# A change to a kernel

A Trainium2 kernel in raw Bass for eight cores. Each change is traced through the code before it is run; then its result is given, and at the end why.

## The inputs

From the reference program:

~~~python
D_MODEL = 1024
BATCH = 8
SEQ = 2048
DEPTH = 1
DEC_BATCH = 128
DEC_SEQ = 1
PAST_LEN = 16384
PAGE_SIZE = 128
D_CONV = D_MODEL
CONV_WIDTH = 31
D_POOL = D_MODEL
POOL_WINDOWS = (2, 4, 8, 16)
POOL_GROUPS = len(POOL_WINDOWS)
POOL_GW = D_POOL // POOL_GROUPS
POOL_MAX = 16
D_FF = ((8 * D_MODEL // 3 + 127) // 128) * 128
N_MOD = 9
D_IN = 2 * D_CONV + D_POOL + 2 * D_MODEL
DN_ALPHA = (2.0 * DEPTH) ** 0.25
DN_BETA = (8.0 * DEPTH) ** -0.25
FFN_RES = 0.5
LN_EPS = 1e-5
kernel_name = "gated_conv_pool_macaron_decoder_step"
def setup_inputs(seed: int = 0) -> dict:
    key = jax.random.key(seed)
    ks = jax.random.split(key, 32)
    f32 = jnp.float32
    def nrm(k, shape, scale):
        return jax.random.normal(k, shape, f32) * scale
    def gain(k, shape):
        return 1.0 + 0.05 * jax.random.normal(k, shape, f32)
    L = DEPTH
    return {
        "x_prompt": nrm(ks[0], (BATCH, SEQ, D_MODEL), 1.0),
        "x_sample": nrm(ks[1], (DEC_BATCH, DEC_SEQ, D_MODEL), 1.0),
        "state_conv": nrm(ks[2], (L, DEC_BATCH, CONV_WIDTH - 1, D_CONV), 0.5),
        "state_pool": nrm(ks[3], (L, DEC_BATCH, POOL_MAX - 1, D_POOL), 1.0),
        "c_prompt": nrm(ks[4], (BATCH, D_MODEL), 1.0),
        "c_sample": nrm(ks[5], (DEC_BATCH, D_MODEL), 1.0),
        "w_ada": nrm(ks[6], (L, D_MODEL, N_MOD * D_MODEL), 0.5 * D_MODEL ** -0.5),
        "b_ada": nrm(ks[7], (L, N_MOD * D_MODEL), 0.01),
        "ffn1_w_in": nrm(ks[8], (L, D_MODEL, 2 * D_FF), D_MODEL ** -0.5),
        "ffn1_w_out": nrm(ks[9], (L, D_FF, D_MODEL), DN_BETA * D_FF ** -0.5),
        "ln1_g": gain(ks[10], (L, D_MODEL)),
        "ln1_b": nrm(ks[11], (L, D_MODEL), 0.02),
        "w_in": nrm(ks[12], (L, D_MODEL, D_IN), D_MODEL ** -0.5),
        "conv_w": nrm(ks[13], (L, CONV_WIDTH, D_CONV), CONV_WIDTH ** -0.5),
        "conv_b": nrm(ks[14], (L, D_CONV), 0.02),
        "conv_ln_g": gain(ks[15], (L, D_CONV)),
        "conv_ln_b": nrm(ks[16], (L, D_CONV), 0.02),
        "w_conv_out": nrm(ks[17], (L, D_CONV, D_MODEL), D_CONV ** -0.5),
        "pool_w": nrm(ks[18], (L, POOL_GROUPS, POOL_GW, POOL_GW), POOL_GW ** -0.5),
        "pool_scale": 1.0 + 0.1 * jax.random.normal(ks[19], (L, D_POOL), f32),
        "w_pool_out": nrm(ks[20], (L, D_POOL, D_MODEL), D_POOL ** -0.5),
        "w_out": nrm(ks[21], (L, D_MODEL, D_MODEL), DN_BETA * D_MODEL ** -0.5),
        "ln2_g": gain(ks[22], (L, D_MODEL)),
        "ln2_b": nrm(ks[23], (L, D_MODEL), 0.02),
        "ffn2_w_in": nrm(ks[24], (L, D_MODEL, 2 * D_FF), D_MODEL ** -0.5),
        "ffn2_w_out": nrm(ks[25], (L, D_FF, D_MODEL), DN_BETA * D_FF ** -0.5),
        "ln3_g": gain(ks[26], (L, D_MODEL)),
        "ln3_b": nrm(ks[27], (L, D_MODEL), 0.02),
    }
~~~

## The kernel

This version passes the check below. Parts that the changes do not touch are left out, as marked.

~~~python
import numpy as np
from contextlib import ExitStack
import concourse.bass as bass
import concourse.mybir as mybir
from concourse.bass_utils import run_bass_kernel_spmd
F32 = mybir.dt.float32
BF16 = mybir.dt.bfloat16
AF = mybir.ActivationFunctionType
ALU = mybir.AluOpType
AX = mybir.AxisListType
D = 1024
KC = 8
DFF = 2816
FC = 22
NP = 1024
SW = 16
# ... lines 17 to 23 left out
NM = 256
# ... lines 25 to 29 left out
NTOEP = 7
# ... lines 31 to 38 left out
        self.tiles = [(c, nb) for c in range(0, w, nb)]
        self.nt = len(self.tiles)
        self.s = w > NP
GA = Grp("a", 1044, 348)
GB = Grp("b", 1024, 512)
# ... lines 44 to 50 left out
    def mark(self, *keys, step=1):
        self.n += step
        for k in keys:
            self.at[k] = self.n
        return self.sem, step
    def wait_ge(self, e, key):
        v = self.known.get(key, 0) if not self.known else self.known[key]
        if self.met.get(id(e), 0) < v:
            self.met[id(e)] = v
            e.wait_ge(self.sem, v)
# ... lines 61 to 63 left out
def emit(tables):
# ... lines 65 to 93 left out
    y_d = {"a": dout("y_a", [KC, 128, NP + SW]), "b": dout("y_b", [KC, 128, NP])}
# ... lines 95 to 105 left out
    with es:
        def sb(name, shape, dt=F32):
            return es.enter_context(nc.sbuf_tensor(name, list(shape), dt))
        ones_bf = sb("ones_bf", [128, 128], BF16)
# ... lines 110 to 122 left out
        VB = sb("VB", [128, KC * GA.W])
        VS = sb("VS", [128, NG * (GHAL + NM)], BF16)
# ... lines 125 to 127 left out
        mean_sb = sb("mean_sb", [128, GA.W])
        rstd_sb = sb("rstd_sb", [128, GA.W])
# ... lines 130 to 141 left out
        ps = es.enter_context(nc.psum_tensor("ps", [128, 8, 512], F32))
# ... lines 143 to 150 left out
        tst = VS[:, 0:7 * 1152].rearrange("p (s n) -> p s n", n=1152)
        conv = VB[:, 0:8192].rearrange("p (g n) -> p g n", n=NM)
# ... lines 153 to 156 left out
        XV = VB[:, :].rearrange("p (c n) -> p c n", n=GA.W)
        hpre = R[:, 14616:14616 + 8352].rearrange("p (c n) -> p c n", n=GA.W)
        shb = cin[:, :, :].rearrange("p c t -> p (c t)").bitcast(BF16)[:, 0:KC * 17].rearrange("p (c t) -> p c t", t=17)
        pre = [XS[:, i, :] for i in range(3)] + [mean_sb[:, :], rstd_sb[:, :]] + [
            R[:, 8352 + 2088 * i:8352 + 2088 * i + 2088].bitcast(F32) for i in range(3)]
        s1, s2 = mean_sb[:, 0:512], rstd_sb[:, 0:512]
        cms, crs = mean_sb[:, 512:512 + NM], rstd_sb[:, 512:512 + NM]
        rflat = ring[:, :, :].rearrange("p s n -> p (s n)")
        hflat = h_t["a"][:, :, :].rearrange("p c n -> p (c n)")
        tsqv = VS[:, 2816:2816 + KC * 192].rearrange("p (c n) -> p c n", n=192)
        kn = lambda a, n: a.rearrange("p (k n) -> p k n", n=n)
        mslot = [poolw[:, :, :, :].rearrange("p a b n -> p (a b n)").bitcast(F32), mean_sb[:, 0:NP], rstd_sb[:, 0:NP]]
# ... lines 169 to 177 left out
        class Quad:
            def __init__(self, g, hh, tbufs, other, xb, yb, cb):
# ... lines 180 to 182 left out
                self.hh, self.xb, self.yb, self.cb = hh, xb, yb, cb
                H, W = self.H, 2 * self.H
                self.W = W
                self.b11, self.b12 = hh[:, 0:4, 0:H], hh[:, 0:4, H:W]
                self.b21, self.b22 = hh[:, 4:8, 0:H], hh[:, 4:8, H:W]
                self.t1, self.t2, self.t4 = [kn(a[:, 0:4 * H], H) for a in tbufs]
                self.t3 = self.b12
                self.first = other[:, 6:8, :].rearrange("p c n -> p (c n)").bitcast(F32)
            def bank(self, banks):
                return ps[:, banks[0]:banks[0] + self.nh, 0:self.w]
# ... lines 193 to 197 left out
        Q1 = Quad(GB, h_t["b"], [xs_bf[:, 4176:6224], xs_bf[:, 0:2048], xs_bf[:, 2048:4096]], h_t["a"], ([0], [1]), [2], [3])
        QA = Quad(GA, h_t["a"], thirds(xs_bf), h_t["b"], ([0, 1], [2, 3]), [6, 7], [4, 5])
        QB = Quad(GB, h_t["b"], thirds(VS), h_t["a"], ([0], [1]), [2], [3])
        def wblock(v):
            return v[:, 0:4, 0:256], v[:, 4:8, 0:256], v[:, 0:4, 256:512], v[:, 4:8, 256:512]
        def chunk(base, g, c):
            return base[:, c * g.W:(c + 1) * g.W]
        def hp(c):
            return hpre[:, c, :]
        def pb(b, g):
            return ps[:, 3 * b:3 * b + g.nt, 0:g.NB]
        def pbs(b):
            return ps[:, 3 * b + 2, 328:344]
        def P3(ap, g):
            return ap.rearrange("p (t n) -> p t n", n=g.NB)
        def bank(b, g):
            return [(ps[:, 3 * b + i, 0:n], c0, n) for i, (c0, n) in enumerate(g.tiles)]
# ... lines 215 to 218 left out
        def pv(name, c):
            i = PV[name] * 8 + c
            return pT[:, i:i + 1]
        def pooled(g, c):
            return pool3[:, c * g.W:(c + 1) * g.W]
        def lnsum(g, i, r0, n):
            hh = h_t[g.name]
            return hh[:, 2 + 2 * i:4 + 2 * i, :].rearrange("p c n -> p (c n)").bitcast(F32)[:, r0:r0 + n]
        def m1_of(g, oc):
            return R[:, 8352 + oc * 2088:8352 + oc * 2088 + 2 * g.W].bitcast(F32) if oc < 5 else chunk(VB, g, oc)
        def pieces(b, g, c0, c1):
            out = []
            while c0 < c1:
                t, o = divmod(c0, g.NB)
                n = min(c1 - c0, g.NB - o)
                out.append((ps[:, 3 * b + t, o:o + n], c0, n))
                c0 += n
# ... lines 236 to 239 left out
        def fold_dst(n):
            return mean_sb[:, 0:1024].bitcast(BF16)[:, (n % 4) * 512:(n % 4) * 512 + 512]
# ... lines 242 to 244 left out
                  ("mb", "b", 5): 16, ("mb", "a", 1): 17}
        def paced(st, u):
            return u < 2 or u % 2 == 0 or st != "f2a" and u == FC - 1
        MID_FOLDS = [(), (), (0,), (3,), (6,), (9,), (12,), (15,)]
        FOLDS = [(), (), (1, 2), (4, 5), (7, 8), (10, 11), (13, 14), ()]
        GATE = {2: 0.5 / ALPHA, 5: 0.5 / ALPHA, 8: 0.5 / ALPHA}
# ... lines 251 to 256 stand in the diff
        def signal(name):
            if name not in signals:
                signals[name] = Signal(es.enter_context(nc.semaphore(name)), tables.get(name, {}))
            return signals[name]
        P = signal("pe_acc")
        A = signal("act_out")
        V = signal("dve_out")
        def DM(name):
            return signal("d_" + name)
# ... lines 266 to 280 left out
        def mod_wait(e, *ms):
            for m, c in ms:
                V.wait_ge(e, ("mod", (8 * m + c) // 4))
        class Steps:
            def __init__(self):
                self.gens = []
            def add(self, g):
                self.gens.append(g)
            def step(self, n=1):
                for _ in range(n):
                    while self.gens:
                        try:
                            next(self.gens[0])
                            break
                        except StopIteration:
                            self.gens.pop(0)
            def drain(self):
                while self.gens:
                    self.step()
        def tensor_program(e):
            bg = Steps()
            held = {}
            def take(banks, sig, key):
                for b in banks:
                    if b in held:
                        held[b][0].wait_ge(e, held[b][1])
                    held[b] = (sig, key)
            def take_group(b, g, sig, key):
                take(range(3 * b, 3 * b + g.nt), sig, key)
            def mmk(outs, lt, rt, k, nk):
                ins = None
                for o, c0, n in outs:
                    ins = e.matmul(o, lt, rt[:, c0:c0 + n], start=(k == 0), stop=(k == nk - 1))
                return ins
            def ada(i, w=None, direct=None):
                key = ("ada", i)
                if direct is None:
# ... lines 318 to 323 left out
                A.wait_ge(e, "cT")
                bk = 6 + i % 2
                take([bk], V, ("mod", i))
                ins = None
                for m in range(4):
                    for k in range(KC):
# ... lines 330 to 344 stand in the diff
                yield
                for k in range(KC + 2):
                    yield
            def early(j, i0, i1):
                key = ("f1a", j // 2)
                v = wv(key, KC, 512)
                for b in range(2):
# ... lines 352 to 354 left out
                    ins = None
                    for k in range(i0, i1):
# ... lines 357 to 359 left out
                        ins = mmk(bank(b, GA), v[:, k, o:o + 128], hp(k), k, KC)
                    if i1 == KC:
                        ins.then_inc(*P.mark(("early", j, b)))
            def shift_bias():
                take([6], V, "shift1")
                for j in range(4):
                    key = ("f1a", j // 2)
                    v = wv(key, KC, 512)
                    for b in range(2):
# ... lines 369 to 371 left out
                        for k in range(KC):
                            ins = e.matmul(ps[:, 6, i * 17:(i + 1) * 17], v[:, k, o:o + 128], shb[:, k, :],
                                           start=(k == 0), stop=(k == KC - 1))
                    if j % 2:
                        ins.then_inc(*P.mark(("shift", j // 2), ("lo", key), ("hi", key)))
            def ffn_in(g, st, ln, hook, b0=0):
                hh = h_t[g.name]
                for blk in range(b0, FC // 2):
                    key = (st, blk)
                    v = wv(key, KC, 512)
                    for jj in range(2):
                        j = 2 * blk + jj
                        for b in range(2):
                            take_group(b, g, *((A, ("z", st, j)), (V, ("hid", st, j)))[b])
                            o = b * 256 + jj * 128
                            for k in range(KC):
# ... lines 388 to 391 left out
                                ins = mmk(bank(b, g), v[:, k, o:o + 128], hh[:, k, :], k, KC)
                                if k == 3 and jj and b:
                                    ins.then_inc(*P.mark(("lo", key)))
                            ins.then_inc(*P.mark(("gu", st, j, b), *([("hi", key)] if jj and b else [])))
                        hook(j)
            def winograd(g, q, st, ln, hook):
                def prod(u, n, banks, left, right, start):
                    jj = u % 2
                    ins = None
                    for k in range(4):
                        for i, b in enumerate(banks):
                            ins = e.matmul(ps[:, b, 0:q.w], left[:, k, jj * 128:(jj + 1) * 128], right[:, k, i * q.w:(i + 1) * q.w],
# ... lines 404 to 407 left out
                    ins.then_inc(*P.mark(("p", st, u, n), *more))
                def quarters(u):
                    return wblock(wv((st, u // 2), KC, 512))
                def p1(u):
# ... lines 412 to 415 left out
                    take(q.xb[u % 2], V, ("m1", st, u))
                    prod(u, 1, q.xb[u % 2], quarters(u)[0], q.b11, True)
                def p2(u):
# ... lines 419 to 422 left out
                    take(q.cb, V, ("c11", st, u))
# ... lines 424 to 432 left out
                def p5(u):
                    V.wait_ge(e, ("S", st, u // 2, 1))
                    V.wait_ge(e, ("T", st, 1))
                    take(q.yb, V, ("c12", st, u))
                    prod(u, 5, q.yb, wsum[st][(u // 2 + 1) % 2][1], q.t1, True)
                def p6(u):
# ... lines 439 to 441 left out
                    prod(u, 6, q.xb[u % 2], wsum[st][(u // 2 + 1) % 2][2], q.t2, False)
# ... lines 443 to 481 left out
            def ffn_out(g, st, fin, hook, mid=None):
                for oc in range(KC):
# ... lines 484 to 486 left out
                    for k in range(FC):
# ... lines 488 to 493 left out
                        ins = mmk(bank(oc % 2, g), v[:, k, :], hid(g, k), k, FC)
                        if k == 10:
                            ins.then_inc(*P.mark(("lo", key)))
                    ins.then_inc(*P.mark(("o", st, oc), ("hi", key)))
                    hook(oc)
            def fold_step(n):
# ... lines 500 to 504 left out
                take([6 + c % 2], A, ("fold", n))
                e.matmul(ps[:, 6 + c % 2, :], poolw[:, gi, 0, ic * 128:(ic + 1) * 128], src[:, 2 * gi, :],
                         start=True, stop=False)
                e.matmul(ps[:, 6 + c % 2, :], poolw[:, gi, 1, ic * 128:(ic + 1) * 128], src[:, 2 * gi + 1, :],
                         start=False, stop=True).then_inc(*P.mark(("fold", n)))
            def conv_unit(st, u):
                take([6 + u % 2], A, ("csq", st, 2 * u + 1))
                for t in range(2):
# ... lines 513 to 516 left out
                    for d in range(ND):
                        ins = e.matmul(ps[:, 6 + u % 2, t * NM:(t + 1) * NM], toep[gi % NTOEP][:, d * 128:(d + 1) * 128],
                                       GP[:, gi, GHAL - d:GHAL - d + NM], start=(d == 0), stop=(d == ND - 1))
                ins.then_inc(*P.mark(("conv", st, u)))
            def conv_ln(st):
                V.wait_ge(e, ("cacc", st))
                DM("s_v").wait_ge(e, 0)
                take([6], V, ("cvar", st))
                for t in range(2):
                    ins = e.matmul(ps[:, 6, :], bones[:, :], scb[:, t].rearrange("p a n -> p (a n)"),
                                   start=(t == 0), stop=(t == 1))
                ins.then_inc(*P.mark(("cst", st)))
# ... lines 529 to 531 left out
            def sample_conv():
                yield
                V.wait_ge(e, "sbf")
                take([7], V, "sst")
                for c in range(KC):
                    ins = e.matmul(ps[:, 7, 0:32], ones_bf[:, :], sbf[:, c].rearrange("p a n -> p (a n)"),
                                   start=(c == 0), stop=(c == KC - 1))
                ins.then_inc(*P.mark("sst"))
                yield
                yield
            def proj(key, b, g, cc, rhs, before=None, order=None, done=(), free=False):
                v = wv(key, KC, 512)
                order = list(range(KC)) if order is None else list(order)
                for n, k in enumerate(order):
                    wsig(key, k // 4).wait_ge(e, key)
                    if before is not None:
                        before(k)
                    ins = mmk(bank(b, g), v[:, k, cc * 128:(cc + 1) * 128], rhs(k), n, KC)
                    if free and k == 3 and n < KC - 1:
                        ins.then_inc(*P.mark(("lo", key)))
                ins.then_inc(*P.mark(*done, *([("hi", key)] if free else []), *([("lo", key)] if free and order[-1] == 3 else [])))
            def gated(st, g, w_g0, ykey, name, rhs, before, order):
                hh = h_t[g.name]
                for half in range(2):
                    gk, yk = (st, "g%d" % (w_g0 + half)), (st, ykey, half)
                    for cc in range(4):
                        oc = half * 4 + cc
                        take_group(0, g, A, ("tanh", st, name, oc))
                        proj(gk, 0, g, cc, lambda k: hh[:, k, :], done=[("ga", st, name, oc)], free=cc == 3)
# ... lines 561 to 567 left out
            def mixer(st, g, ln):
                hh = h_t[g.name]
                hr = lambda k: hh[:, k, :]
# ... lines 571 to 580 left out
                bg.drain()
                for i, c in enumerate(UORD):
# ... lines 583 to 601 left out
                bg.drain()
                gated(st, g, 6, "co", "a", lambda c: chunk(VS, g, c), silu_ready, None)
                for oc in range(KC):
                    take_group(oc % 2, g, V, ("v", st, oc))
                    proj((st, "o", oc // 4), oc % 2, g, oc % 4, lambda c: pooled(g, c),
                         (lambda c: V.wait_ge(e, ("mg", st, c))) if oc == 0 else None, None, [("o", st, oc)], oc % 4 == 3)
            def tail(g, st, fin):
                n = TPARTS[2][1]
# ... lines 610 to 626 stand in the diff
                            V.wait_ge(e, ("hid", fin, k))
                            ins = e.matmul(ps[:, bk, 0:rn], v[:, k, :], hid(g, k)[:, r0:r0 + rn],
                                           start=(k == 0), stop=(k == FC - 1))
# ... lines 630 to 639 stand in the diff
            early(0, 0, 4)
            ada(3)
            early(0, 4, 8)
            early(1, 0, 8)
            early(2, 0, 8)
            ada(0, direct=VS[:, 0:SLOT])
            ada(1, direct=VS[:, SLOT:2 * SLOT])
# ... lines 647 to 650 left out
            bg.add(ln_stats(GA, "1a", GA.tiles))
            winograd(GB, Q1, "f1b", "0b", lambda u: bg.step(1) if paced("f1b", u) else None)
            bg.drain()
# ... lines 654 to 659 left out
            ffn_out(GB, "o1b", "f1b", hook_o1b, mid_o1b)
            bg.add(ln_stats(GB, "1b", GB.tiles))
            mixer("ma", GA, "1a")
            bg.add(ln_stats(GA, "2a", GA.tiles))
            mixer("mb", GB, "1b")
            bg.add(ln_stats(GB, "2b", GB.tiles, 4))
# ... lines 666 to 669 left out
            bg.drain()
            ffn_out(GA, "o2a", "f2a", lambda oc: None)
            bg.add(ln_stats(GA, "3a", GA.tiles))
            winograd(GB, QB, "f2b", "2b", lambda u: bg.step(1) if paced("f2b", u) else None)
            bg.drain()
            tail(GB, "t", "f2b")
        def scalar_program(e):
            bg = Steps()
            def act(out, in_, func, *keys, bias=0.0, scale=1.0):
                e.activation(out=out, in_=in_, func=func, bias=bias, scale=scale).then_inc(*A.mark(*keys))
            def ln(g, name, bname, mod, tiles, behind, bk=6):
                hh = h_t[g.name]
                r0, rn = tiles[0][0], sum(n for _, n in tiles)
                for sig, key in behind:
                    sig.wait_ge(e, key)
                for i, (c0, n) in enumerate(tiles):
                    P.wait_ge(e, ("st", name, i))
                    act(mean_sb[:, c0:c0 + n], ps[:, bk, 0:n], AF.Copy, ("ms", name, i))
                    act(rstd_sb[:, c0:c0 + n], ps[:, bk, 0:n], AF.Square, ("ms2", name, i))
                    if i < len(tiles) - 1:
                        yield
                rs = rstd_sb[:, r0:r0 + rn]
                V.wait_ge(e, ("var", name, len(tiles) - 1))
                act(rs, rs, AF.Ln, ("lnl", name), bias=epsT[:, 1:2])
                A.wait_ge(e, ("lnl", name))
                act(rs, rs, AF.Exp, ("rstd", name), scale=-0.5)
                yield
                for k in range(KC + 2):
                    c = k - 1
                    if 0 <= c < KC:
                        v = chunk(VB, g, c)[:, r0:r0 + rn]
                        V.wait_ge(e, ("lnv", name, c))
                        act(v, v, AF.Identity, ("lnb", name, c), bias=pv(bname, c))
                        if mod is not None:
                            A.wait_ge(e, ("lnb", name, c))
                            mod_wait(e, (mod, c), (mod + 1, c))
                            act(hh[:, c, 0:NP], v[:, 0:NP], AF.Identity, ("h", name, c), bias=modp(mod, c), scale=modp(mod + 1, c))
                    yield
# ... lines 708 to 719 left out
            def winograd(q, st, ln, hook):
                def take_snap(name, n, free, u):
# ... lines 722 to 724 left out
                    act(q.split(q.snap(name, u)), q.bank(q.xb[u % 2]), AF.Copy, (name, st, u))
# ... lines 726 to 764 left out
            def conv_ln(st, g):
# ... lines 766 to 774 left out
                for k in range(NG // 2 + 1):
                    u = k - 1
                    if u >= 0:
                        c = u // 2
                        for t in range(2):
# ... lines 780 to 785 left out
                            act(slst[:, c % 4, gi % 4, :], conv[:, gi, :], AF.Silu, ("cs", st, gi),
                                bias=cpv[:, 2, gi:gi + 1], scale=cpv[:, 1, gi:gi + 1])
# ... lines 788 to 813 left out
            def mixer(st, g, behind, other):
# ... lines 815 to 824 left out
                bg.drain()
                def conv_unit(u):
# ... lines 827 to 837 left out
                    for t in range(2):
# ... lines 839 to 841 left out
                        act(sq[:, t * NM:(t + 1) * NM], pc, AF.Square, ("csq", st, gi), bias=cpv[:, 0, gi:gi + 1])
                for i, c in enumerate(UORD):
# ... lines 844 to 851 left out
                    if st == "mb":
                        act(U[:, :, 0:UH], uhalo[:, c, :, :], AF.Copy, ("U0", st, i))
                    if g.s:
                        for q in range(NQ):
                            for ap, cc, n in pieces(b, g, q * NM, (q + 1) * NM):
                                act(U[:, q, UH + cc - q * NM:UH + cc - q * NM + n], ap, AF.Copy, ("Um", st, i))
                        act(ups[:, c, :], pbs(b), AF.Copy, ("U", st, i))
                    else:
                        act(U[:, :, UH:UR], pb(b, g).rearrange("p t (q n) -> p (t q) n", n=NM), AF.Copy, ("Um", st, i), ("U", st, i))
                    A.wait_ge(e, ("Um", st, i))
                    act(uhalo[:, c, :, :], U[:, :, NM:UR], AF.Copy, ("uh", st, i))
# ... lines 863 to 871 left out
                bg.drain()
# ... lines 873 to 879 left out
            for i in range(1, KC, 2):
                e.dma_start(out=chunk(VB, GA, i), in_=x_d["a"][i]).then_inc(*DM("s_x%d" % i).mark(0, step=16))
# ... lines 882 to 886 left out
            for c in (1, 4, 6):
                DM("s_x%d" % c).wait_ge(e, 0)
                mod_wait(e, (0, c), (1, c))
                act(h_t["a"][:, c, 0:NP], chunk(VB, GA, c)[:, 0:NP], AF.Identity, ("h", "0a", c), bias=modp(0, c), scale=modp(1, c))
            keep(3)
            ffn_in(GA, "f1a", [], lambda j: finish_early(j - 4) if j < 8 else None, 2)
            def h0b(c):
# ... lines 894 to 896 left out
                act(h_t["b"][:, c, 0:NP], XS[:, c % 2, 0:NP], AF.Identity, ("h", "0b", c), bias=modp(0, c), scale=modp(1, c))
# ... lines 898 to 905 left out
            bg.add(ln(GA, "1a", "ln1_b", 3, GA.tiles, [(V, ("fe", 3)), (A, ("fez", 2))]))
            winograd(Q1, "f1b", "1a", lambda u: bg.step(1) if paced("f1b", u) else None)
            bg.drain()
            def fold_step(n):
                P.wait_ge(e, ("fold", n))
                if n < 4:
                    V.wait_ge(e, ("lnv", "1a", 7))
                else:
                    DM("s_wo%d" % (n % 4)).wait_ge(e, n - 4)
                act(fold_dst(n), ps[:, 6 + n % 2, :], AF.Copy, ("fold", n))
            V.wait_ge(e, ("hid", "f1b", FC - 1))
            for oc in range(KC):
                for n in MID_FOLDS[oc]:
                    fold_step(n)
                square(GB, "o1b", oc)
                for n in FOLDS[oc]:
                    fold_step(n)
            bg.add(ln(GB, "1b", "ln1_b", 3, GB.tiles, [(DM("s_wo%d" % n), 12 + n) for n in range(4)] + [(V, ("lnv", "1a", 7))]))
            mixer("ma", GA, [(V, ("sum", "1b"))], "1b")
            bg.add(ln(GA, "2a", "ln2_b", 6, GA.tiles, [(V, ("cn", "ma", 15))]))
            mixer("mb", GB, [(V, ("sum", "2a"))], "2a")
            bg.add(ln(GB, "2b", "ln2_b", 6, GB.tiles, [(V, ("cn", "mb", 15))], 4))
            winograd(QA, "f2a", "2b", lambda u: bg.step(1) if paced("f2a", u) else None)
            bg.drain()
# ... lines 930 to 932 left out
            bg.add(ln(GA, "3a", "ln3_b", None, GA.tiles, [(V, ("lnv", "2b", 7))]))
            winograd(QB, "f2b", "3a", lambda u: bg.step(1) if paced("f2b", u) else None)
            bg.drain()
            V.wait_ge(e, ("hid", "f2b", FC - 1))
            hh = h_t["b"]
            for part, (r0, rn) in enumerate(TPARTS):
                st = "t%d" % part
                for oc in range(KC):
                    v = chunk(VB, GB, oc)[:, r0:r0 + rn]
                    V.wait_ge(e, ("v", st, oc))
                    if part < 2:
                        if oc == 2:
                            V.wait_ge(e, ("ls", st, 1))
                        if oc < 2 and part == 1:
                            V.wait_ge(e, ("sum", "3b0"))
# ... lines 948 to 971 stand in the diff
                e.tensor_tensor(out=out, in0=in0, in1=in1, op=op).then_inc(*V.mark(*keys))
            def stt(out, in0, scalar, in1, op0, op1, *keys):
                e.scalar_tensor_tensor(out=out, in0=in0, scalar=scalar, in1=in1, op0=op0, op1=op1).then_inc(*V.mark(*keys))
            def tsc(out, in0, s1_, s2_, op0, op1, *keys):
                e.tensor_scalar(out=out, in0=in0, scalar1=s1_, scalar2=s2_, op0=op0, op1=op1).then_inc(*V.mark(*keys))
            def tmul(out, in0, s, *keys):
# ... lines 978 to 984 left out
            def ada(i):
                src = ps[:, 6 + i % 2, 0:68].rearrange("p (m t) -> p m t", t=17)
                dst = modT[:, 4 * i:4 * i + 4, :]
                bb = baT[:, 4 * i:4 * i + 4].unsqueeze(2).to_broadcast([128, 4, 17])
                m = i // 2
                DM("s_p").wait_ge(e, 1)
                P.wait_ge(e, ("ada", i))
                if m in (1, 4, 7):
                    stt(dst, src, 1.0, bb, ALU.add, ALU.add, ("mod", i))
                elif m in GATE:
                    V.wait_ge(e, ("ba", m))
# ... lines 996 to 1009 stand in the diff
                if g.s and mod is not None:
                    mset(hh[:, :, NP + SW:g.W], 0.0, ("hpad", name))
                yield
                for k in range(KC + 2):
                    c = k - 2
                    if mod is not None and g.s and c >= 0:
                        t = ts[:, 4 + c % 2, :]
                        mod_wait(e, (mod, c), (mod + 1, c))
                        A.wait_ge(e, ("lnb", name, c))
                        if c >= 2:
                            V.wait_ge(e, ("hs", name, c - 2))
                        tt(t, chunk(VB, g, c)[:, NP:NP + SW], mods(mod + 1, c), ALU.mult, ("hst", name, c))
                        V.wait_ge(e, ("hst", name, c))
                        tt(hh[:, c, NP:NP + SW], t, mods(mod, c), ALU.add, ("hs", name, c))
                    if k < KC:
                        v = chunk(VB, g, k)[:, r0:r0 + rn]
                        V.wait_ge(e, ("v", st, k))
                        V.wait_ge(e, ("sum", name))
                        tt(v, v, ms, ALU.subtract, ("lnc", name, k))
                        V.wait_ge(e, ("lnc", name, k))
                        A.wait_ge(e, ("rstd", name))
                        stt(v, v, pv(gname, k), rs, ALU.mult, ALU.mult, ("lnv", name, k))
                    yield
            def ffn_in(g, st, hook, b0=0):
                for j in range(2 * b0, FC):
# ... lines 1035 to 1040 left out
                    tt(P3(hid(g, j), g), pb(1, g), P3(z, g), ALU.mult, ("hid", st, j))
                    hook(j)
            def weight_sum(st, b, *which):
# ... lines 1044 to 1047 left out
                for i in which:
# ... lines 1049 to 1054 left out
                    x, y, op = {1: (a21, a22, ALU.add), 2: (a22, w[3], ALU.subtract), 3: (a11, a21, ALU.subtract),
                                4: (a12, w[2], ALU.subtract)}[i]
                    tt(w[i], x, y, op, ("S", st, b, i))
            def token_sum(q, st, i):
# ... lines 1059 to 1062 left out
                out, x, y = {1: (q.t1, q.b12, q.b11), 2: (q.t2, q.b22, q.t1), 3: (q.t3, q.b22, q.b12), 4: (q.t4, q.b21, q.t2)}[i]
                tt(out, x, y, ALU.subtract, ("T", st, i))
            def winograd(g, q, st, hook):
# ... lines 1066 to 1070 left out
                def mult1(u):
                    P.wait_ge(e, ("p", st, u, 4))
                    A.wait_ge(e, ("z11", st, u))
                    tt(q.split(hid(g, u)[:, 0:q.H]), q.bank(q.xb[u % 2]), q.split(q.snap("s1", u)), ALU.mult, ("m1", st, u))
# ... lines 1075 to 1084 left out
                def mult2(u):
                    A.wait_ge(e, ("z12", st, u))
                    V.wait_ge(e, ("c22", st, u))
                    tt(hid(g, u)[:, q.H:q.W], q.snap("s16", u), q.snap("s167", u), ALU.mult, ("hid", st, u))
# ... lines 1089 to 1101 left out
            def sums(g, st, name, oc, r0, n):
                if oc == 0:
                    return
                hh = h_t[g.name]
                for i in range(2):
                    a = chunk(VB, g, oc)[:, r0:r0 + n] if i == 0 else scr[oc % 2][:, r0:r0 + n]
                    acc = lnsum(g, i, r0, n)
# ... lines 1109 to 1112 left out
                    if oc == 1:
                        first = chunk(VB, g, 0)[:, r0:r0 + n] if i == 0 else scr[0][:, r0:r0 + n]
# ... lines 1115 to 1120 left out
            def resid(g, st, name, oc, gm, x, inplace, r0=0, n=None, pp=None, summed=True):
# ... lines 1122 to 1126 left out
                if g.s:
                    t, t2 = ts[:, oc % 2, :], ts[:, 2 + oc % 2, :]
# ... lines 1129 to 1131 left out
                    if inplace:
                        V.wait_ge(e, ("t", st, oc))
                        tt(t2, x[:, NP:NP + SW], t, ALU.add, ("t2", st, oc))
                        V.wait_ge(e, ("t2", st, oc))
# ... lines 1136 to 1176 left out
            def sample_conv_state(c):
# ... lines 1178 to 1184 left out
                e.tensor_scalar_add(out=ctx[:, c, :], in0=ctx[:, c, :], scalar1=pv("conv_b", c)).then_inc(*V.mark(("scs", c)))
# ... lines 1186 to 1338 left out
            def mixer(st, g, name, xsig):
# ... lines 1340 to 1365 left out
                bg.drain()
# ... lines 1367 to 1384 left out
                bg.drain()
# ... lines 1386 to 1395 left out
            mset(ones_bf[:, :], 1.0 / D, "ones")
# ... lines 1397 to 1400 left out
            for m, f in GATE.items():
                tmul(baT[:, m * 8:(m + 1) * 8], baT[:, m * 8:(m + 1) * 8], f, ("ba", m))
# ... lines 1403 to 1415 left out
            for c in (0, 2, 3, 5, 7):
                mod_wait(e, (0, c), (1, c))
                DM("s_x%d" % c).wait_ge(e, 0)
                tsc(h_t["a"][:, c, 0:NP], chunk(VB, GA, c)[:, 0:NP], modp(1, c), modp(0, c), ALU.mult, ALU.add, ("h", "0a", c))
            tt(ctx[:, :, :], XV[:, :, NP:NP + SW], modT[:, 8:16, 1:17], ALU.mult, ("hst", "0a"))
# ... lines 1421 to 1423 left out
            p6 = ps[:, 6, 0:136].rearrange("p (i t) -> p i t", t=17)
# ... lines 1425 to 1440 left out
            for oc in range(KC):
                A.wait_ge(e, ("h", "0a", 6))
                V.wait_ge(e, ("hst", "0a"))
                resid(GA, "o1a", "1a", oc, 2, chunk(VB, GA, oc), True)
# ... lines 1445 to 1457 left out
            bg.add(ln(GA, "1a", "ln1_g", 3, GA.tiles, "o1a"))
# ... lines 1459 to 1461 left out
            winograd(GB, Q1, "f1b", lambda u: bg.step(1) if paced("f1b", u) else None)
            bg.drain()
            for oc in range(KC):
# ... lines 1465 to 1471 left out
                resid(GB, "o1b", "1b", oc, 2, XS[:, oc % 3, 0:GB.W], False)
            bg.add(ln(GB, "1b", "ln1_g", 3, GB.tiles, "o1b"))
            mixer("ma", GA, "2a", None)
            bg.add(ln(GA, "2a", "ln2_g", 6, GA.tiles, "ma"))
            mixer("mb", GB, "2b", None)
            bg.add(ln(GB, "2b", "ln2_g", 6, GB.tiles, "mb", 4))
# ... lines 1478 to 1483 left out
            bg.drain()
# ... lines 1485 to 1494 left out
            bg.add(ln(GA, "3a", "ln3_g", None, GA.tiles, "o2a"))
            V.wait_ge(e, ("v", "o2a", 7))
            P.wait_ge(e, ("o", "o2a", 7))
            winograd(GB, QB, "f2b", lambda u: bg.step(1) if paced("f2b", u) else None)
            bg.drain()
            for part, (r0, rn) in enumerate(TPARTS):
# ... lines 1501 to 1532 stand in the diff
                s = ring_uses[key] % NSLOT
                m = (n // 256) * 128
                a, z = ((0, m), (m, n))[h]
                i = ring_uses[key]
                if i >= NSLOT:
                    old, m_old = uses[i - NSLOT]
# ... lines 1539 to 1655 left out
        def sync_program(e):
            bg = Steps()
            def ln(g, name, mod, dst, tiles):
                r0, rn = tiles[0][0], sum(n for _, n in tiles)
                for i in range(len(tiles)):
                    yield
                for k in range(KC + 2):
                    c = k - 1
                    if 0 <= c < KC:
                        v = chunk(VB, g, c)[:, r0:r0 + rn]
                        A.wait_ge(e, ("lnb", name, c))
                        if mod is None:
                            nn = min(rn, (NP + SW if g.s else NP) - r0)
                            e.dma_start(out=dst[c][:, r0:r0 + nn], in_=v[:, 0:nn]).then_inc(*DM("yo%d" % c).mark((name, c), step=16))
                        else:
                            if g.s:
                                pass
                            e.dma_start(out=dst[c], in_=v).then_inc(*DM("xo%d" % c).mark((name, c), step=16))
                    yield
# ... lines 1675 to 1698 left out
            def mixer(st, g, prev, x1):
# ... lines 1700 to 1714 left out
                bg.drain()
# ... lines 1716 to 1718 left out
                def siluln(c):
                    d_ = chunk(VS, g, c)[:, 0:NP]
# ... lines 1721 to 1738 left out
            for i in range(0, KC, 2):
                e.dma_start(out=chunk(VB, GA, i), in_=x_d["a"][i]).then_inc(*DM("s_x%d" % i).mark(0, step=16))
# ... lines 1741 to 1743 left out
            for gi in range(NG):
# ... lines 1745 to 1747 left out
                e.dma_start(out=tp_dr[gi], in_=tst[:, gi % 7, :]).then_inc(*DM("tw%d" % (gi % 7)).mark(gi, step=16))
            for c in range(KC):
# ... lines 1750 to 1754 left out
                e.dma_start(out=XS[:, c % 2, 0:GB.W], in_=x_d["b"][c]).then_inc(*DM("xi%d" % (c % 2)).mark(("0b", c), step=16))
# ... lines 1756 to 1759 left out
            bg.add(ln(GA, "1a", 3, xr_d["a", 1], GA.tiles))
            for j in range(FC):
                bg.step(1)
            bg.drain()
            P.wait_ge(e, ("p", "f1b", FC - 1, 3))
            for c in range(3):
                if c == 1:
                    e.dma_start(out=VS[:, FO:FO + SLOT].bitcast(F32), in_=pool_w[:, :]).then_inc(*DM("s_pw").mark(0, step=16))
                feed("o1b", x_d["b"], None, GB.W, c)
# ... lines 1769 to 1772 left out
            for oc in range(KC):
                if oc > 0:
                    feed("o1b", x_d["b"], None, GB.W, oc + 2)
                for n in MID_FOLDS[oc] + FOLDS[oc]:
                    fold_out(n)
            bg.add(ln(GB, "1b", 3, xr_d["b", 1], GB.tiles))
            mixer("ma", GA, "o1b", xr_d["a", 1])
            bg.add(ln(GA, "2a", 6, xr_d["a", 2], GA.tiles))
            mixer("mb", GB, "ma", xr_d["b", 1])
# ... lines 1782 to 1787 left out
            bg.add(ln(GB, "2b", 6, xr_d["b", 2], GB.tiles))
            for j in range(FC):
                bg.step(1)
            bg.drain()
# ... lines 1792 to 1794 left out
            bg.add(ln(GA, "3a", None, y_d["a"], GA.tiles))
            for j in range(FC):
                bg.step(1)
            bg.drain()
            V.wait_ge(e, ("v", "o2a", 7))
            def feed_tail(part, c):
                slots = YSLOTS[part]
                if c >= KC:
                    return
                r0, rn = TPARTS[part]
                if c >= len(slots):
                    V.wait_ge(e, ("v", "t%d" % part, c - len(slots)))
                else:
                    P.wait_ge(e, ("p", "f2b", 19 if part < 2 else 21, 3))
                DM("xo%d" % c).wait_ge(e, ("2b", c))
                e.dma_start(out=slots[c % len(slots)][:, 0:rn], in_=xr_d["b", 2][c][:, r0:r0 + rn]).then_inc(
                    *DM("xt%d%d" % (part, c % len(slots))).mark(c, step=16))
            for part in range(3):
                for c in range(len(YSLOTS[part])):
                    feed_tail(part, c)
# ... lines 1815 to 1831 stand in the diff
        with nc.Block() as block:
            block.tensor(tensor_program)
            block.scalar(scalar_program)
            block.vector(vector_program)
            block.gpsimd(gpsimd_program)
            block.sync(sync_program)
# ... lines 1838 to 1841 left out
def _consts():
# ... lines 1843 to 1848 left out
    for g, w in enumerate(POOL_W):
# ... lines 1850 to 1861 left out
def make_in_maps(x_prompt, x_sample, state_conv, state_pool, c_prompt, c_sample,
# ... lines 1863 to 1865 left out
                 ffn2_w_in, ffn2_w_out, ln3_g, ln3_b):
    f = lambda a: np.ascontiguousarray(np.asarray(a, dtype=np.float32))
    mask, bones, invc = _consts()
    pvec = np.concatenate([_fm(f(v)[0]) for v in
                           (ln1_g, ln1_b, ln2_g, ln2_b, ln3_g, ln3_b, conv_b, conv_ln_g, conv_ln_b, pool_scale)], axis=1)
    cw = f(conv_w)[0]
    V = np.zeros((32, 4, NG, ND, 4), np.float32)
# ... lines 1873 to 1914 left out
def kernel(**inputs):
# ... lines 1916 to 1921 left out
    yp, ys, ncp, npp, ncs, nps = [], [], [], [], [], []
    for i in range(8):
# ... lines 1924 to 1926 left out
        yp.append(yg.transpose(0, 4, 3, 1, 2).reshape(2 * NP, D))
# ... lines 1928 to 1937 left out
    return (c(np.stack(yp, axis=0)), c(np.concatenate(ys, axis=0)), c(np.stack(ncp, axis=0)[None]),
            c(np.stack(npp, axis=0)[None]), c(np.concatenate(ncs, axis=0)[None]), c(np.concatenate(nps, axis=0)[None]))
~~~

## The check

Each version is built for the chip and then run in the instruction-level simulator with its race detector on. The run must end, and the outputs must be finite and agree with the reference within bounds. A version can fail by a data race, a semaphore race, a deadlock, NaN or inf, wrong values, a read of memory that it has not written, or a refusal by the build. The simulator fills memory that was never written with NaN and refuses most reads of bytes that still belong to an earlier tile.

## Change 1, to the kernel above

~~~diff
--- before.py
+++ after.py
@@ -251,6 +251,8 @@
         UORD = (6, 0, 4, 2, 7, 1, 5, 3)
         SLAST = {"o1a": "1a", "o1b": "1b", "ma": "2a", "mb": "2b", "o2a": "3a"}
         TPARTS = ((0, 512), (512, 320), (832, 192))
+        TSTEP = (2, 2, 1, 2, 1, 2, 1, 2)
+        TBANK = (2, 5, 0, 3)
         YSLOTS = [[xsl[:, 0:512], xsl[:, 512:1024]], [xsl[:, 1024:1344], xsl[:, 1344:1664]],
                   [xsl[:, 1664 + 192 * i:1856 + 192 * i] for i in range(7)]]
         signals = {}
@@ -330,15 +332,16 @@
                         ins = e.matmul(ps[:, bk, m * 17:(m + 1) * 17], v[:, k, m * 128:(m + 1) * 128], cT[:, k, :],
                                        start=(k == 0), stop=(k == KC - 1))
                 ins.then_inc(*P.mark(key, ("lo", key), ("hi", key)))
-            def ln_stats(g, ln, tiles, bk=6):
+            def ln_stats(g, ln, tiles, bk=6, bk2=None):
                 hh = h_t[g.name]
+                bk2 = bk + 1 if bk2 is None else bk2
                 for i, (c0, n) in enumerate(tiles):
                     V.wait_ge(e, ("sum", ln))
                     V.wait_ge(e, "ones")
                     take([bk], A, ("ms2", ln, i))
-                    take([bk + 1], V, ("var", ln, i))
+                    take([bk2], V, ("var", ln, i))
                     e.matmul(ps[:, bk, 0:n], ones_bf[:, :], hh[:, 0, c0:c0 + n], start=True, stop=True)
-                    e.matmul(ps[:, bk + 1, 0:n], ones_bf[:, :], hh[:, 1, c0:c0 + n], start=True,
+                    e.matmul(ps[:, bk2, 0:n], ones_bf[:, :], hh[:, 1, c0:c0 + n], start=True,
                              stop=True).then_inc(*P.mark(("st", ln, i)))
                     if i < len(tiles) - 1:
                         yield
@@ -610,17 +613,21 @@
                 c0 = TPARTS[2][0]
                 hh = h_t[g.name]
                 def stat(c):
-                    A.wait_ge(e, ("tsq", c))
                     if c == 0:
                         take([6], V, "tvar")
                         take([7], V, "tvar")
-                    e.matmul(ps[:, 6, 0:n], ones_bf[:, :], hh[:, c, c0:c0 + n], start=(c == 0), stop=(c == KC - 1))
+                        take([1], A, "tms2")
+                    A.wait_ge(e, ("tcp", c))
+                    for bk in (6, 1):
+                        ins = e.matmul(ps[:, bk, 0:n], ones_bf[:, :], hh[:, c, c0:c0 + n], start=(c == 0), stop=(c == KC - 1))
+                    ins.then_inc(*P.mark(("tsm", c)))
+                    (V if c == KC - 1 else A).wait_ge(e, ("tsq", c))
                     e.matmul(ps[:, 7, 0:n], ones_bf[:, :], tsqv[:, c, :], start=(c == 0),
                              stop=(c == KC - 1)).then_inc(*P.mark(("tst", c)))
                 for part, (r0, rn) in enumerate(TPARTS):
                     for oc in range(KC):
                         v = wsl[oc].rearrange("p (k n) -> p k n", n=128)
-                        bk = 3 * (oc % 2) + part if part < 2 else (2, 5, 0, 3, 1, 4)[oc % 6]
+                        bk = 3 * (oc % 2) + part if part < 2 else TBANK[oc % 4]
                         DM("wt%d" % oc).wait_ge(e, 0)
                         take([bk], V, ("v", st + str(part), oc))
                         for k in range(FC):
@@ -630,10 +637,11 @@
                         ins.then_inc(*P.mark(("o", st + str(part), oc)))
                         if part == 2 and oc > 1:
                             stat(oc - 2)
-                        bg.step(1 if part < 2 else 2)
-                    bg.drain()
+                        bg.step(1 if part < 2 else TSTEP[oc])
+                    if part != 1:
+                        bg.drain()
                     if part < 2:
-                        bg.add(ln_stats(g, "3b%d" % part, [(r0, rn)]))
+                        bg.add(ln_stats(g, "3b%d" % part, [(r0, rn)], *((1, 4) if part else ())))
                 stat(KC - 2)
                 stat(KC - 1)
             ada(2)
@@ -948,24 +956,24 @@
                         act(scr[oc % 2][:, r0:r0 + rn], v, AF.Square, ("sq", st, oc))
                     else:
                         act(hh[:, oc, r0:r0 + rn], v, AF.Copy, ("tcp", oc))
-                        act(tsqv[:, oc, :], v, AF.Square, ("tsq", oc))
-                    bg.step(1 if part < 2 else 2)
-                bg.drain()
+                        if oc < KC - 1:
+                            act(tsqv[:, oc, :], v, AF.Square, ("tsq", oc))
+                    bg.step(1 if part < 2 else TSTEP[oc])
+                if part != 1:
+                    bg.drain()
                 if part < 2:
-                    bg.add(ln(GB, "3b%d" % part, "ln3_b", None, [(r0, rn)], [(V, ("lnv", "3a", 7))]))
+                    bg.add(ln(GB, "3b%d" % part, "ln3_b", None, [(r0, rn)], [(V, ("lnv", "3a", 7))], *((1,) if part else ())))
             c0, n = TPARTS[2]
-            P.wait_ge(e, ("tst", KC - 1))
-            act(mean_sb[:, c0:c0 + n], ps[:, 6, 0:n], AF.Copy, "tms")
-            act(rstd_sb[:, c0:c0 + n], ps[:, 6, 0:n], AF.Square, "tms2")
+            P.wait_ge(e, ("tsm", KC - 1))
+            act(rstd_sb[:, c0:c0 + n], ps[:, 1, 0:n], AF.Square, "tms2")
             V.wait_ge(e, "tvar")
             act(rstd_sb[:, c0:c0 + n], rstd_sb[:, c0:c0 + n], AF.Ln, "tln", bias=epsT[:, 1:2])
             A.wait_ge(e, "tln")
             act(rstd_sb[:, c0:c0 + n], rstd_sb[:, c0:c0 + n], AF.Exp, "trstd", scale=-0.5)
             V3 = VB[:, 0:KC * NP].rearrange("p (c n) -> p c n", n=NP)[:, :, c0:c0 + n]
-            for i in range(2):
-                for c in range(4 * i, 4 * i + 4, 2):
-                    V.wait_ge(e, ("tmul", i))
-                    act(V3[:, c, :], V3[:, c, :], AF.Identity, ("ty", c), bias=pv("ln3_b", c), scale=pv("ln3_g", c))
+            V.wait_ge(e, ("tmul", 0))
+            for c in range(4):
+                act(V3[:, c, :], V3[:, c, :], AF.Identity, ("ty", c), bias=pv("ln3_b", c), scale=pv("ln3_g", c))
         def vector_program(e):
             bg = Steps()
             def tt(out, in0, in1, op, *keys):
@@ -996,14 +1004,15 @@
                     stt(dst, src, GATE[m], bb, ALU.mult, ALU.add, ("mod", i))
                 else:
                     tt(dst, src, bb, ALU.add, ("mod", i))
-            def ln(g, name, gname, mod, tiles, st, bk=6):
+            def ln(g, name, gname, mod, tiles, st, bk=6, bk2=None):
                 hh = h_t[g.name]
+                bk2 = bk + 1 if bk2 is None else bk2
                 r0, rn = tiles[0][0], sum(n for _, n in tiles)
                 for i, (c0, n) in enumerate(tiles):
                     rs = rstd_sb[:, c0:c0 + n]
                     P.wait_ge(e, ("st", name, i))
                     A.wait_ge(e, ("ms2", name, i))
-                    tt(rs, ps[:, bk + 1, 0:n], rs, ALU.subtract, ("var", name, i))
+                    tt(rs, ps[:, bk2, 0:n], rs, ALU.subtract, ("var", name, i))
                     if i < len(tiles) - 1:
                         yield
                 ms, rs = mean_sb[:, r0:r0 + rn], rstd_sb[:, r0:r0 + rn]
@@ -1501,32 +1510,39 @@
                 st = "t%d" % part
                 for oc in range(KC):
                     slots = YSLOTS[part]
-                    bk = 3 * (oc % 2) + part if part < 2 else (2, 5, 0, 3, 1, 4)[oc % 6]
+                    bk = 3 * (oc % 2) + part if part < 2 else TBANK[oc % 4]
                     DM("xt%d%d" % (part, oc % len(slots))).wait_ge(e, oc)
                     for c in range(oc + 1):
                         DM("yo%d" % c).wait_ge(e, ("3a", c))
                     resid(GB, st, "3b%d" % part, oc, 8, slots[oc % len(slots)][:, 0:rn], False, r0, rn, ps[:, bk:bk + 1, 0:rn], part < 2)
-                    bg.step(1 if part < 2 else 2)
-                bg.drain()
+                    if part == 2 and oc == KC - 1:
+                        v = chunk(VB, GB, oc)[:, r0:r0 + rn]
+                        V.wait_ge(e, ("v", st, oc))
+                        tt(tsqv[:, oc, :], v, v, ALU.mult, ("tsq", oc))
+                    bg.step(1 if part < 2 else TSTEP[oc])
+                if part != 1:
+                    bg.drain()
                 if part < 2:
-                    bg.add(ln(GB, "3b%d" % part, "ln3_g", None, [(r0, rn)], st))
+                    bg.add(ln(GB, "3b%d" % part, "ln3_g", None, [(r0, rn)], st, *((1, 4) if part else ())))
             c0, n = TPARTS[2]
+            V3 = VB[:, 0:KC * NP].rearrange("p (c n) -> p c n", n=NP)[:, :, c0:c0 + n]
+            b4 = lambda a: a.unsqueeze(1).to_broadcast([128, 4, n])
+            vs = [V3[:, 0:4, :], V3[:, 4:8, :]]
+            rs = rstd_sb[:, c0:c0 + n]
+            P.wait_ge(e, ("tsm", KC - 1))
+            V.wait_ge(e, ("v", "t2", KC - 1))
+            tt(vs[0], vs[0], b4(ps[:, 6, 0:n]), ALU.subtract, ("tsub", 0))
             P.wait_ge(e, ("tst", KC - 1))
             A.wait_ge(e, "tms2")
-            tt(rstd_sb[:, c0:c0 + n], ps[:, 7, 0:n], rstd_sb[:, c0:c0 + n], ALU.subtract, "tvar")
-            V3 = VB[:, 0:KC * NP].rearrange("p (c n) -> p c n", n=NP)[:, :, c0:c0 + n]
-            b4 = lambda a: a[:, c0:c0 + n].unsqueeze(1).to_broadcast([128, 4, n])
-            vs = [V3[:, 0:4, :], V3[:, 4:8, :]]
-            V.wait_ge(e, ("v", "t2", KC - 1))
-            for i, v in enumerate(vs):
-                tt(v, v, b4(mean_sb), ALU.subtract, ("tsub", i))
+            tt(rs, ps[:, 7, 0:n], rs, ALU.subtract, "tvar")
+            tt(vs[1], vs[1], b4(ps[:, 6, 0:n]), ALU.subtract, ("tsub", 1))
             for i, v in enumerate(vs):
                 A.wait_ge(e, "trstd")
                 V.wait_ge(e, ("tsub", i))
-                tt(v, v, b4(rstd_sb), ALU.mult, ("tmul", i))
-                for c in range(4 * i + 1, 4 * i + 4, 2):
-                    V.wait_ge(e, ("tmul", i))
-                    tsc(V3[:, c, :], V3[:, c, :], pv("ln3_g", c), pv("ln3_b", c), ALU.mult, ALU.add, ("ty", c))
+                tt(v, v, b4(rs), ALU.mult, ("tmul", i))
+            for c in range(4, 8):
+                V.wait_ge(e, ("tmul", 1))
+                tsc(V3[:, c, :], V3[:, c, :], pv("ln3_g", c), pv("ln3_b", c), ALU.mult, ALU.add, ("ty", c))
         def gpsimd_program(e):
             uses = []
             def load_half(key, src, n, h):
@@ -1815,17 +1831,17 @@
             for part, (r0, rn) in enumerate(TPARTS):
                 for oc in range(KC):
                     feed_tail(part, oc + len(YSLOTS[part]))
-                    bg.step(1 if part < 2 else 2)
-                bg.drain()
+                    bg.step(1 if part < 2 else TSTEP[oc])
+                if part != 1:
+                    bg.drain()
                 if part < 2:
                     bg.add(ln(GB, "3b%d" % part, None, y_d["b"], [(r0, rn)]))
             c0, n = TPARTS[2]
             V3 = VB[:, 0:KC * NP].rearrange("p (c n) -> p c n", n=NP)[:, :, c0:c0 + n]
-            for i in range(2):
-                for c in range(4 * i, 4 * i + 4):
-                    (V if c % 2 else A).wait_ge(e, ("ty", c))
-                e.dma_start(out=y_d["b"][4 * i:4 * i + 4, :, c0:c0 + n].rearrange("c p n -> p c n"),
-                            in_=V3[:, 4 * i:4 * i + 4, :]).then_inc(*DM("yp%d" % i).mark(0, step=16))
+            for i in (0, 2, 1, 3):
+                (V if i > 1 else A).wait_ge(e, ("ty", 2 * i + 1))
+                e.dma_start(out=y_d["b"][2 * i:2 * i + 2, :, c0:c0 + n].rearrange("c p n -> p c n"),
+                            in_=V3[:, 2 * i:2 * i + 2, :]).then_inc(*DM("yp%d" % i).mark(0, step=16))
             for name, s in list(signals.items()):
                 if name.startswith("d_"):
                     s.wait_ge(e, "all")
~~~

### Trace

**Step 1. Hunks in order.**
- `TSTEP = (2, 2, 1, 2, 1, 2, 1, 2)` (sum 13) and `TBANK = (2, 5, 0, 3)` are new names in `emit`.
- Tensor `ln_stats` gains `bk2`, defaulting to `bk + 1`.
- Tensor `tail`: `stat` writes the mean into banks 6 and 1, adds mark `("tsm", c)`, and waits V for `("tsq", 7)`. Part 2 rotates four banks, the drain after part 1 goes, and 3b1 uses banks 1 and 4.
- Scalar tail: `tsq` 7 and `tms` are dropped, bank 1 feeds `tms2`, and scalar finishes chunks 0 to 3.
- Vector `ln` gains `bk2`. Its tail computes `tsq` 7, subtracts the mean straight from bank 6, and finishes chunks 4 to 7.
- Sync: same step counts, and four output DMAs `yp0` to `yp3` in place of two.

**Step 2. Do the four `Steps` queues stay aligned without the drain?** For one tile, `ln_stats` yields 1 + 10 times, scalar `ln` 1 + 10, vector `ln` 1 + 10, and sync `ln` 1 + 10: 11 each. Part 1 takes 8 steps of 3b0, leaving yields 9, 10 and 11.

In part 2, oc 0 takes y9 and y10. At oc 1 the first step takes y11; the second meets StopIteration, pops, and runs y1 of 3b1. Then oc 2 takes y2, oc 3 y3 and y4, oc 4 y5, oc 5 y6 and y7, oc 6 y8, oc 7 y9 and y10, and the drain y11. All engines use the same `TSTEP[oc]`, so they agree.

**Step 3. Can y1 of 3b1 block in a ring?** Tensor at oc 1 issues its own matmuls, then waits V `("sum", "3b1")`, which belongs to part 1 of vector, and takes banks 1 and 4. Scalar at oc 1 waits P `st`, copies and squares bank 1, and waits V `var`. Vector at oc 1 has done `resid` 1 (which needs P `("o","t2",1)`, issued before the stats), then waits `st` and `ms2` and writes `var`. Each wait points to an earlier point of the other queue.

Middle trip, oc 4: tensor takes bank 2 after V `("v","t2",0)`, issues, then `stat(2)` waits for scalar's `tcp` 2 and `tsq` 2. Scalar at oc 3 ran y4, c = 1, needing `lnv` 1, made by vector's y3 at oc 3, which needs only `rstd` from oc 1. Last trip: scalar's y10 needs `lnv` 7, made by vector's y9 in its own oc 7. No ring appears.

**Step 4. Arguments.** `*((1, 4) if part else ())` lands on `bk, bk2` in tensor and vector; scalar's `(1,)` lands on `bk`. The other calls shown with `bk` 4 keep `bk2` = 5. The generator arguments (`st` = "t1" among them) are bound at `bg.add`, so a later change of `st` does not reach them.

**Step 5. Bank 1 has three successive users; are they ordered?** Part 1 uses bank 1 for even oc, so `held[1]` is V `("v","t1",6)`. The 3b1 stats wait for it and leave A `("ms2","3b1",0)`. At oc 2, `stat(0)` runs `take([1], A, "tms2")`, which waits that `ms2`; the Copy to `mean_sb` precedes it on scalar's FIFO. Bank 4's last holder is V `("v","t1",7)`, and later nothing in part 2 names bank 4 because `TBANK` is 2, 5, 0, 3. Bank 1 is no longer in the part-2 rotation either.

The PSUM page says that accumulation bits are cleared per bank by `first_mm`. The open groups in 6, 1 and 7 sit in separate banks, and the 3b1 stats never return after y1, so no group's partial sum is lost.

**Step 6. Bank collisions at the end.** After `tsm` 7, scalar reads bank 1, vector reads bank 6, and tensor may still write bank 7 for the last square. These are three different banks. The `tsm` increment rides on the bank-1 matmul, and the tensor page states that MATMULs complete in program order, so bank 6 is also final. Vector reads bank 7 only after `P.wait_ge(e, ("tst", KC - 1))`. The PSUM page's rule that two engines must not share a bank and quadrant is met.

**Step 7. Does `tsub` 0 overwrite chunks that scalar still reads?** It writes `VB` chunks 0 to 3, columns 832 to 1023, after P `tsm` 7. Tensor reached that mark only after A `tsq` 6 and A `tcp` 7, so all scalar reads of those columns are done. `tsub` 1 covers chunks 4 to 7; the only later reader is vector's own `tsq` 7, and `tst` 7 required V `("tsq", 7)`. The RAW on `v` is closed by `V.wait_ge(e, ("v", "t2", KC - 1))`.

**Step 8. New `tsq` 7.** `tt(tsqv[:, oc, :], v, v, ALU.mult, ("tsq", oc))` writes the same 192 bf16 columns that scalar used to write. It follows `V.wait_ge(e, ("v", st, oc))`. Key `("tsq", 7)` is now marked on V alone and awaited on V alone; 0 to 6 are on A. Both inputs are SBUF at partition 0, so the operands are legal.

**Step 9. `hh` columns.** `tcp` writes columns 832 to 1023 of each chunk. The 3b1 stats read chunks 0 and 1 at 512 to 831. The part-1 fp32 sums at 512 to 831 lie in bf16 columns 0 to 639 of chunks 3 and 5. Removing the drain therefore exposes no overlap. The part-0 sums fill chunks 2 and 4, but `("sum","3b0")` was met in part 1.

**Step 10. Final arithmetic.** Scalar squares the mean from bank 1 into `rs`. Vector forms `ps[7] - rs`, scalar takes Ln with epsilon and Exp at -0.5, and vector multiplies after `trstd`. Each subtract has one PSUM input, as the PSUM page requires. The broadcast `ps[:, 6, 0:n]` holds tile-local columns 0 to 191, matching `n` = 192. `tms` has no wait left in the printed code.

Scalar's `Identity` covers 0 to 3 after `tmul` 0; vector's `tsc` covers 4 to 7 after its wait on `tmul` 1. Together that is all eight chunks.

**Step 11. Output DMAs.** i = 0 waits A `ty` 1, i = 2 V `ty` 5, i = 1 A `ty` 3, i = 3 V `ty` 7. Each covers chunks 2i and 2i+1, and the lower chunk's instruction precedes on the same FIFO. The slices match in shape. Two more semaphores are needed; the full count cannot be formed from the printed lines, but growth is two. The final loop waits all `d_` signals. The `yo` semaphores carry 3b0 and 3b1 with no printed wait between those two increments.

**Step 12. Weighing.** No fault was found. The riskiest new access is the tensor write of bank 1 by `stat(0)` after the 3b1 statistics; `take([1], A, "tms2")`, waiting on the held `ms2`, closes it. What remains uncertain is the omitted body of `resid` and `sums` and the semaphore total. The forecast is a pass.

Verdict before the run: it passes the check (chance of passing: 88 in 100).

### Result

The version passed the check. It also gave the right result on a Trainium2 chip.

## Why change 1 passed

A near version failed with a data race:

~~~text
PsumBankConflict: PSUM bank conflict (core 0): Activation READ(ps) and the earlier DVE READ(ps) both use PSUM bank 6, partitions 0-31, and nothing orders them: the earlier instruction is DVE instruction #1352 and engine Activation is only synchronized with DVE instructions through #1351.
Prior Instruction I-15059 : DVE TensorTensor out=[dt.float32@VB_set+832:[[8352, 128], [1024, 4], [1, 192]]] in=[dt.float32@VB_set+832:[[8352, 128], [1024, 4], [1, 192]], dt.float32@ps_set+3072:[[4096, 128], [0, 4], [1, 192]]] op=AluOpType.subtract  update:S[dve_out]++1
[cut]
~~~

From that version to this one:

~~~diff
--- before.py
+++ after.py
@@ -617,7 +617,9 @@
                         take([6], V, "tvar")
                         take([7], V, "tvar")
+                        take([1], A, "tms2")
                     A.wait_ge(e, ("tcp", c))
-                    e.matmul(ps[:, 6, 0:n], ones_bf[:, :], hh[:, c, c0:c0 + n], start=(c == 0),
-                             stop=(c == KC - 1)).then_inc(*P.mark(("tsm", c)))
+                    for bk in (6, 1):
+                        ins = e.matmul(ps[:, bk, 0:n], ones_bf[:, :], hh[:, c, c0:c0 + n], start=(c == 0), stop=(c == KC - 1))
+                    ins.then_inc(*P.mark(("tsm", c)))
                     (V if c == KC - 1 else A).wait_ge(e, ("tsq", c))
                     e.matmul(ps[:, 7, 0:n], ones_bf[:, :], tsqv[:, c, :], start=(c == 0),
@@ -964,5 +966,5 @@
             c0, n = TPARTS[2]
             P.wait_ge(e, ("tsm", KC - 1))
-            act(rstd_sb[:, c0:c0 + n], ps[:, 6, 0:n], AF.Square, "tms2")
+            act(rstd_sb[:, c0:c0 + n], ps[:, 1, 0:n], AF.Square, "tms2")
             V.wait_ge(e, "tvar")
             act(rstd_sb[:, c0:c0 + n], rstd_sb[:, c0:c0 + n], AF.Ln, "tln", bias=epsT[:, 1:2])
~~~

After `tsm` 7 two engines start on the mean at once. Scalar runs `act(rstd_sb[:, c0:c0 + n], ps[:, 1, 0:n], AF.Square, "tms2")`. Vector runs `tt(vs[0], vs[0], b4(ps[:, 6, 0:n]), ALU.subtract, ("tsub", 0))`. Both wait on the same P mark, and neither waits for the other.

What keeps this right is `for bk in (6, 1):`, which computes the mean twice, so each engine has its own bank. `take([1], A, "tms2")` orders the second copy behind the 3b1 statistics' reads of bank 1.

The near version had only the bank 6 matmul, and its Square read `ps[:, 6, 0:n]`. The message names the DVE subtract at `VB_set+832` with `ps_set+3072`, which is 6 x 512, so that is `tsub` 0. The Activation read was ordered only through #1351, one instruction short of it.

The deciding rule comes from the message and the PSUM page alike: two engines may not use one bank and quadrant at once, reads against reads included. This version also ran correctly on the chip. The near version on a chip: not run; the page measures colliding reads as wrong data with an error status.

The trace in hindsight. The forecast was right. Step 6 decided it: scalar on bank 1, vector on bank 6, tensor on bank 7.

Step 5 is false where it says "Bank 4's last holder is V `("v","t1",7)`, and later nothing in part 2 names bank 4". The 3b1 statistics run at oc 1 of part 2, take bank 4 and write it, leaving V `("var","3b1",0)` as holder. No later `take` in part 2 uses bank 4, so the conclusion stands.

The recounted step totals, yields and columns in steps 2, 3 and 9 hold. Step 12's doubts, the omitted `resid` and `sums` bodies and the semaphore total, are settled for this run by the pass. So is step 11's unprinted `yo` wait. Step 12 ranked the bank 1 write riskiest; the near failure was the shared read of bank 6.

To carry over. When a change makes a second engine read a PSUM result directly, check whether another engine reads that same bank after the same wait. Two unordered reads of one PSUM bank and quadrant by different engines conflict, so look for separate banks or a wait between them.
